# A change to a kernel

A Trainium2 kernel in raw Bass. Each change is traced through the code before it is run; then its result is given, and at the end why.

## The inputs

From the reference program:

~~~python
D_MODEL = 1024
BATCH = 1
SEQ = 512
DEPTH = 1
HEAD_DIM = 64
NSA_HEADS = 8
NSA_GROUPS = 2
NSA_HPG = NSA_HEADS // NSA_GROUPS
CMP_LEN = 32
CMP_STRIDE = 16
CMP_HIDDEN = 2 * HEAD_DIM
SLC_BLOCK = 64
SLC_TOPN = 8
WINDOW = 256
FORCE_BONUS = 1.0e4
DIFF_HEADS = 4
FOX_HEADS = 8
N_BRANCH = 3
BRANCH_WIDTH = 512
D_FF = 2816
CONV_W = 3
Q_BLOCK = 128
EPS = 1e-6
NEG = -1.0e30
NSA_Q = NSA_HEADS * HEAD_DIM
NSA_KV = 3 * 2 * NSA_GROUPS * HEAD_DIM
NSA_GATE = 3 * NSA_HEADS
DIFF_Q = DIFF_HEADS * 2 * HEAD_DIM
DIFF_K = DIFF_HEADS * 2 * HEAD_DIM
DIFF_V = DIFF_HEADS * 2 * HEAD_DIM
FOX_Q = FOX_HEADS * HEAD_DIM
FOX_K = FOX_HEADS * HEAD_DIM
FOX_V = FOX_HEADS * HEAD_DIM
FOX_F = FOX_HEADS
MERGE_G = N_BRANCH * D_MODEL
IN_SIZES = (NSA_Q, NSA_KV, NSA_GATE, DIFF_Q, DIFF_K, DIFF_V, FOX_Q, FOX_K, FOX_V, FOX_F, MERGE_G)
D_IN = NSA_Q + NSA_KV + NSA_GATE + DIFF_Q + DIFF_K + DIFF_V + FOX_Q + FOX_K + FOX_V + FOX_F + MERGE_G
kernel_name = "hybrid_nsa_diff_fox_convffn"
def setup_inputs(seed: int = 0) -> dict:
    key = jax.random.key(seed)
    ks = jax.random.split(key, 24)
    f32 = jnp.float32
    n = lambda k, shape, scale: (jax.random.normal(k, shape, f32) * scale)
    gain = lambda k, shape: 1.0 + 0.02 * jax.random.normal(k, shape, f32)
    L, hd = CMP_LEN, HEAD_DIM
    return {
        "x": jax.random.normal(ks[0], (BATCH, SEQ, D_MODEL), f32),
        "attn_norm_g": gain(ks[1], (DEPTH, D_MODEL)),
        "w_in": n(ks[2], (DEPTH, D_MODEL, D_IN), D_MODEL ** -0.5),
        "nsa_q_g": gain(ks[3], (DEPTH, hd)),
        "nsa_k_g": gain(ks[4], (DEPTH, 3, hd)),
        "cmp_pe": n(ks[5], (DEPTH, 2, L, hd), 0.02),
        "cmp_w1": n(ks[6], (DEPTH, 2, L * hd, CMP_HIDDEN), (L * hd) ** -0.5),
        "cmp_w2": n(ks[7], (DEPTH, 2, CMP_HIDDEN, hd), CMP_HIDDEN ** -0.5),
        "diff_q_g": gain(ks[8], (DEPTH, hd)),
        "diff_k_g": gain(ks[9], (DEPTH, hd)),
        "diff_lam": n(ks[10], (DEPTH, 4, hd), 0.1),
        "diff_subln_g": gain(ks[11], (DEPTH, 2 * hd)),
        "fox_q_g": gain(ks[12], (DEPTH, hd)),
        "fox_k_g": gain(ks[13], (DEPTH, hd)),
        "fox_b": jax.random.uniform(ks[14], (DEPTH, FOX_HEADS), f32, 1.0, 4.0),
        "w_br": n(ks[15], (DEPTH, N_BRANCH, BRANCH_WIDTH, D_MODEL), BRANCH_WIDTH ** -0.5),
        "w_o": n(ks[16], (DEPTH, D_MODEL, D_MODEL), D_MODEL ** -0.5),
        "ffn_norm_g": gain(ks[17], (DEPTH, D_MODEL)),
        "w_up": n(ks[18], (DEPTH, D_MODEL, 2 * D_FF), D_MODEL ** -0.5),
        "conv_w": n(ks[19], (DEPTH, CONV_W, D_FF), CONV_W ** -0.5),
        "conv_b": n(ks[20], (DEPTH, D_FF), 0.02),
        "w_down": n(ks[21], (DEPTH, D_FF, D_MODEL), D_FF ** -0.5),
    }
def setup_inputs(seed=0):
    import zlib
    import numpy as np
    out = dict(_drawn_inputs(seed))
    spreads = {}
    factors = {'attn_norm_g': 3.057,
     'nsa_q_g': 8.0,
     'nsa_k_g': 8.0,
     'cmp_pe': 8.0,
     'diff_q_g': 7.556,
     'diff_k_g': 6.541,
     'diff_subln_g': 6.041,
     'fox_q_g': 8.0,
     'fox_k_g': 8.0,
     'ffn_norm_g': 3.997,
     'conv_b': 5.638}
    for name, (base, spread) in spreads.items():
        noise = np.random.default_rng([zlib.crc32(name.encode()), seed]).standard_normal(out[name].shape)
        drawn = base * np.exp(spread * noise) if base else spread * noise
        out[name] = __import__('jax').numpy.asarray(drawn.astype(out[name].dtype))
    for name, factor in factors.items():
        out[name] = (out[name] * factor).astype(out[name].dtype)
    return out
~~~

## The kernel

This version passes the check below. Parts that the changes do not touch are left out, as marked.

~~~python
import concourse.bass as bass
from concourse import mybir
from contextlib import ExitStack
import math
P = 128
S = 512
D = 1024
HD = 64
TT = S // P
KD = D // P
D_FF = 2816
NF = D_FF // P
# ... lines 13 to 20 left out
C_SUBLN = C_CONVB + NF
C_QG = C_SUBLN + 1
C_KG = C_QG + 3
C_PE = C_KG + 5
C_LAM = C_PE + 32
C_FOXB = C_LAM + 4 * HD
C_END = C_FOXB + 8
K_ID, K_D, K_W, K_M, K_DC, K_SEL, K_VALID, K_U = 0, 128, 640, 1152, 1280, 1408, 2432, 2433
K_END = 3329
NSA, DIFF, FOX = 0, 1, 2
# ... lines 31 to 43 left out
N_DOWN = NF // 2
# ... lines 45 to 47 left out
SLOPES8 = [2.0 ** -(h + 1) for h in range(8)]
# ... lines 49 to 54 left out
def span(u):
    kind, h, c, i = u
    s0 = max(0, i - 2) * P if kind == "win" else 0
    return s0, (i + 1) * P - s0
# ... lines 59 to 65 left out
def attention_events(m):
# ... lines 67 to 69 left out
    at = {}
    def put(j, *event):
        at.setdefault(j, []).append(event)
# ... lines 73 to 100 left out
    for q in range(U):
        if has_pv(m, q):
            put(q + 1, "C", q)
            put(q + t_lag, "A", q)
            put(q + t_lag + (1 if m == FOX and q % TT == 0 and q else 0), "E", q)
# ... lines 106 to 111 stand in the diff
        if h % 2:
            put(last + o_lag + 2, "OS", h // 2)
# ... lines 114 to 126 stand in the diff
        b = BI[(m, "gate1")]
# ... lines 128 to 133 stand in the diff
    return first + out
def build(nc, x, wblk, w1, w2, params, consts, out):
    f32, f32r = mybir.dt.float32, mybir.dt.float32r
    ACT, ALU, AX = mybir.ActivationFunctionType, mybir.AluOpType, mybir.AxisListType
    KB = 1024
    place, results = {}, [0] * 8
    def plan(key, bank):
        place[key] = (bank, results[bank])
        results[bank] += 1
    turn = 0
    def plan_t(key):
        nonlocal turn
        plan(key, 4 + turn % 2)
        turn += 1
# ... lines 148 to 156 left out
    for m in (NSA, DIFF, FOX):
# ... lines 158 to 177 left out
        for e in EVENTS[m]:
# ... lines 179 to 187 left out
                        spare = 1 - f // GATE_STEPS % 2
            elif e[0] == "A":
# ... lines 190 to 195 stand in the diff
                plan((e[0], e[1]), spare)
            elif e[0] == "OT":
# ... lines 198 to 213 left out
    with ExitStack() as ctx:
        base = -(-nc.sbuf_base // 64) * 64
        used = [0]
        def at(name, shape, dt, off):
            size = 4
            for s in shape[1:]:
                size *= s
            used[0] = max(used[0], off + size)
            return nc.alloc_sbuf_tensor_at(name, shape, dt, offset=base + off)
# ... lines 223 to 227 left out
        RX = (32 + 8 * (RING + 2)) * KB
        x0 = at("x0", [P, TT, D], f32, RX)
        nrm = [at(f"nrm{i}", [P, TT, S], f32, RX + 8 * KB * i) for i in range(2)]
        prob = at("prob", [P, 6, S], f32, RX)
# ... lines 232 to 234 left out
        RA = RX + 16 * KB
        stage = at("stage", [P, K_U], f32, RA)
        xn0 = at("xn0", [P, TT, D], f32, RA + 16 * KB)
        q_hl = at("q_hl", [P, 8, S], f32r, RA)
        k_hh = at("k_hh", [P, 8, S], f32r, RA + 16 * KB)
        k_ll = at("k_ll", [P, 8, S], f32r, RA + 32 * KB)
# ... lines 241 to 245 left out
        biasC = at("biasC", [P, TT, 8, 32], f32r, RA + 24 * KB)
# ... lines 247 to 250 left out
        RM = RA + 72 * KB
        cx = at("cx", [P, 2, S], f32, RM)
        cpe = at("cpe", [P, 2, 16, 2, 32], f32, RM + 4 * KB)
        pc = at("pc", [P, 2, 2, 4, 32], f32, RM)
# ... lines 255 to 259 left out
        kc_hh = at("kc_hh", [P, 2, 32], f32r, RM + 14 * KB)
        kc_l = at("kc_l", [P, 2, 2, 32], f32r, RM + 14 * KB + 512)
# ... lines 262 to 272 stand in the diff
        pt_l = at("pt_l", [P, 1920], f32r, RX + 6 * KB + 512)
        otmp = at("otmp", [HD, S], f32, RX + 14 * KB)
        osum = at("osum", [P, S], f32, RC + 15 * KB)
        v_hl = [at(f"v_hl{t}", [P, 8, 2, HD], f32r, RA + ((88 + 4 * t) if t < 3 else 48) * KB) for t in range(TT)]
        prob_f = [at(f"prob_f{n}", [P, P * (n + 1)], f32, off) for n, off in enumerate((RA + 54 * KB, RA + 54 * KB + 512, RA + 52 * KB + 512, RC + 13 * KB))]
        fT = at("fT", [P, S], f32r, RC + 17 * KB)
# ... lines 279 to 287 left out
        RK = RC + 19 * KB
        ident = at("ident", [P, P], f32, RK)
        identr = at("identr", [P, P], f32r, RK + 512)
        par = at("par", [P, C_END], f32, RK + KB)
        RS = RK + KB + -(-4 * C_END // 32) * 32
        so = [RS]
        def small(name, shape, dt=f32):
            t = at(name, shape, dt, so[0])
            n = 4
            for s in shape[1:]:
                n *= s
            so[0] += -(-n // 32) * 32
            return t
# ... lines 301 to 308 left out
        nmx = small("nmx", [P, 64])
        lsum = small("lsum", [P, 64])
# ... lines 311 to 321 left out
        lprod = small("lprod", [P, 2, HD])
        lamt = small("lamt", [P, 2])
# ... lines 324 to 329 stand in the diff
        ps = [ctx.enter_context(nc.psum_tensor(f"ps{i}", [P, S], f32)) for i in range(8)]
        def sem(name):
            return ctx.enter_context(nc.semaphore(name))
        psum_full = [sem(f"psum_full{i}") for i in range(8)]
        psum_free = [sem(f"psum_free{i}") for i in range(8)]
# ... lines 335 to 340 left out
        id_in, par_in, const_in, cw_in, h_in = (sem(n) for n in ("id_in", "par_in", "const_in", "cw_in", "h_in"))
# ... lines 342 to 351 left out
        xn_ready = sem("xn_ready")
        hi_taken = sem("hi_taken")
# ... lines 354 to 360 stand in the diff
        const_ready = sem("const_ready")
        k_zero = sem("k_zero")
        k_twice = sem("k_twice")
        v_hi, rl_ready, p_scaled, pt_hi, o_low, oT_lo = (sem(n) for n in ("v_hi", "rl_ready", "p_scaled", "pt_hi", "o_low", "oT_lo"))
        mean_ready, guess_ready, sub_rstd, pool_link = (sem(n) for n in ("mean_ready", "guess_ready", "sub_rstd", "pool_link"))
# ... lines 366 to 377 left out
        def free(eng, key):
            b, r = place[key]
            eng.wait_ge(psum_free[b], r + 1)
        def full(eng, key):
            b, r = place[key]
            eng.wait_ge(psum_full[b], r + 1)
# ... lines 384 to 406 left out
        def bank(key):
            return ps[place[key][0]]
        hi_order = [("N", 0, k) for k in range(KD)]
        for m in (NSA, DIFF, FOX):
            for name in PROJ[m]:
                hi_order += [("T", m, name, c) for c in T_CHUNKS.get(name, [])]
                if name == "nq":
                    hi_order[-2:-2] = [("KCT",), ("F",)]
# ... lines 415 to 424 stand in the diff
        rs_order += [(n, r) for n in ("fq", "fk") for r in range(2)] + [("N", 1)]
        rs_at = {k: n + TT for n, k in enumerate(rs_order)}
        def operands(m, u):
            kind, h, c, i = u
# ... lines 429 to 434 left out
        def unit_no(m, j):
            return sum(len(units_of(q)) for q in range(m)) + j
# ... lines 437 to 442 left out
        def v_cols(u):
            kind, h, c, i = u
# ... lines 445 to 484 left out
        def _(act):
            links = [0]
            def link(ins):
                links[0] += 1
                ins.then_inc(act_link, 1)
                act.wait_ge(act_link, links[0])
# ... lines 491 to 501 left out
            def take_hi(key, dst, src, scale):
                full(act, key)
                nc.scalar.activation(dst, src, ACT.Copy, scale=scale).then_inc(hi_taken, 1)
# ... lines 505 to 508 left out
            def post(m, name):
# ... lines 510 to 531 left out
                elif name == "dv":
                    for t in range(TT):
                        key = ("P", m, name, t)
                        full(act, key)
                        nc.scalar.activation(V[:, t, :], bank(key)[:, :], ACT.Copy).then_inc(psum_free[place[key][0]], 1)
            def post_t(m, name, chunks=()):
                if name == "small":
                    act.wait_ge(const_ready, 1)
                    free(act, ("ST",))
                    nc.scalar.activation(gsm[:, :, :], smallt[:, :, 0:24], ACT.Exp, scale=-1.0).then_inc(small_a, 1)
                    act.wait_ge(small_v, 1)
                    link(nc.scalar.activation(lf1[:, :, :], logf[:, :, :], ACT.Abs))
                    link(nc.scalar.activation(lf1[:, :, :], lf1[:, :, :], ACT.Exp, scale=-1.0))
                    nc.scalar.activation(lf2[:, :, :], lf1[:, :, :], ACT.Ln, bias=1.0).then_inc(small_a, 1)
# ... lines 546 to 561 stand in the diff
                            ins = nc.scalar.activation(k_hh[home, 2 * (chunk - 4) + e, :], src, ACT.Copy, scale=gain)
                    ins.then_inc(hi_taken, 1)
            def compression(part):
                if part == 0:
                    full(act, ("H", 0))
                    b = place[("H", 0)][0]
                    nc.scalar.activation(chid[:, 0, 0:64], ps[b][:, 0:64], ACT.Gelu_apprx_tanh).then_inc(psum_free[b], 1)
# ... lines 569 to 573 left out
                    ins.then_inc(psum_free[b], 1)
                    nc.scalar.preload_act_table_set(LN_EXP)
                elif part == 1:
                    full(act, ("KC",))
                    nc.scalar.activation(ksq[:, :], bank(("KC",))[0:HD, 0:HD], ACT.Square).then_inc(ksq_ready, 1)
                    act.wait_ge(kss_ready, 1)
                    inv_rms(rstd[0:HD, 0:1], kss[:, :], HD)
# ... lines 581 to 587 stand in the diff
                act.wait_ge(x_sums, t + 1)
                link(nc.scalar.activation(lnv[:, t:t + 1], ss[:, t:t + 1], ACT.Ln, scale=1.0 / D, bias=epsc[:, :]))
                nc.scalar.activation(rstd[:, t:t + 1], lnv[:, t:t + 1], ACT.Exp, scale=-0.5).then_inc(rstd_ready, 1)
            for t in range(TT):
                act.wait_ge(x_in[t], 16)
                nc.scalar.activation(xn0[:, t, 0:S], x0[:, t, 0:S], ACT.Square, accum_out=xss[:, t, 0:1]).then_inc(xsq_a, 1)
# ... lines 594 to 602 left out
            for m in (NSA, DIFF, FOX):
                units = units_of(m)
                if m > NSA:
                    nc.scalar.preload_act_table_set(LN_EXP)
                if m == NSA:
# ... lines 608 to 610 left out
                    nc.scalar.activation(smT[:, :], ps[b][0:32, :], ACT.Copy).then_inc(psum_free[b], 1)
                    split(BI[(m, "nq1")])
                    post_t(m, "small")
                    split(BI[(m, "sw0")])
                    compression(0)
# ... lines 616 to 621 stand in the diff
                    post_t(m, "nq", (2, 3))
                else:
# ... lines 624 to 635 left out
                for e in EVENTS[m]:
                    what, j = e[0], e[1] if len(e) > 1 else None
                    if what == "T":
# ... lines 639 to 649 stand in the diff
                        full(act, ("A", m, j))
# ... lines 651 to 656 stand in the diff
                            free(act, ("OH", j - 1))
                        nc.scalar.activation(otmp[:, :], bank(("OH", j))[64:128, :], ACT.Copy).then_inc(o_low, 1)
                    elif what == "OS":
                        free(act, ("OH", 2 * j + 1))
                        nc.scalar.activation(oT_h[:, j, :], osum[:, :], ACT.Copy).then_inc(oT_hi, 1)
                    elif what == "E" and pv_index(m, j) % 2 == 1:
                        s0, n = span(units[j])
# ... lines 664 to 666 left out
                    elif what == "G":
                        for f in range(e[1], e[2]):
                            if (f + 1) % GATE_STEPS == 0:
# ... lines 670 to 673 left out
                                b = place[("G", m, c)][0]
                                nc.scalar.activation(gate[:, c, :], ps[b][:, :], ACT.Tanh, scale=0.5).then_inc(psum_free[b], 1)
# ... lines 676 to 694 stand in the diff
                        b = place[("OT", m, j)][0]
                        full(act, ("OT", m, j))
                        nc.scalar.activation(oT_h[:, :, j * P:(j + 1) * P], ps[b][:, :].rearrange("p (k t) -> p k t", k=4), ACT.Copy,
                                             scale=par[:, C_SUBLN:C_SUBLN + 1] if m == DIFF else 1.0).then_inc(oT_hi, 1)
# ... lines 699 to 708 left out
            def squares(n):
                for t in range(TT):
                    nc.scalar.activation(sq[:, 0, :], hid[:, t, n * S:(n + 1) * S], ACT.Square,
                                         accum_out=sst[:, t, n:n + 1]).then_inc(sst_ready, 1)
# ... lines 713 to 748 left out
        def _(dve):
            links = [0]
            def link(ins):
                links[0] += 1
                ins.then_inc(dve_link, 1)
                dve.wait_ge(dve_link, links[0])
# ... lines 755 to 765 left out
            def take_lo(key, dst, hi, src, scale):
                dve.wait_ge(hi_taken, hi_at[key])
                b = place[key][0]
                nc.vector.scalar_tensor_tensor(dst, src, scale, hi.bitcast(f32), ALU.mult, ALU.subtract).then_inc(psum_free[b], 1)
            def post(m, name):
# ... lines 771 to 800 left out
                elif name == "cmp":
                    for kv in range(2):
# ... lines 803 to 813 left out
                        for g in range(2):
                            pairs = cx[:, g, :].rearrange("p (n r two) -> p two r n", r=8, two=2)[:, 0]
                            for r in range(2):
                                c0 = C_PE + 16 * kv + 8 * r
# ... lines 818 to 821 left out
            def post_t(m, name, chunks=()):
                if name == "small":
# ... lines 824 to 828 left out
                    fb = par[:, C_FOXB:C_FOXB + 8].unsqueeze(1).to_broadcast([P, TT, 8])
# ... lines 830 to 833 left out
                    nc.vector.tensor_reduce(lamt[:, :], lprod[:, :, :], AX.X, ALU.add).then_inc(small_v, 1)
# ... lines 835 to 838 left out
                    link(nc.vector.tensor_scalar(lf1[:, :, :], logf[:, :, :], 0.0, None, ALU.min))
                    nc.vector.tensor_tensor(logf[:, :, :], lf1[:, :, :], lf2[:, :, :], ALU.subtract).then_inc(small_v, 1)
# ... lines 841 to 851 stand in the diff
                        home, other = slice(64 * e, 64 * e + 64), slice(64 - 64 * e, 128 - 64 * e)
                        if chunk < 4:
                            hi = q_hl[home, q_slot(m, 2 * chunk + e), :]
                            lows = [q_hl[other, q_slot(m, 2 * chunk + e), :]]
                        else:
                            n = 2 * (chunk - 4) + e
# ... lines 858 to 864 stand in the diff
                    dve.wait_ge(ksq_ready, 1)
                    nc.vector.tensor_reduce(kss[:, :], ksq[:, :], AX.X, ALU.add).then_inc(kss_ready, 1)
# ... lines 867 to 871 left out
                    ins.then_inc(psum_free[b], 1)
# ... lines 873 to 875 left out
                    nc.vector.tensor_scalar(ktok[:, 1, :], ps[b][0:HD, 0:HD], rstd[0:HD, 0:1], None, ALU.mult).then_inc(psum_free[b], 1)
                elif part == 2:
                    dve.wait_ge(hi_taken, hi_at[("KCT",)])
                    for e in range(2):
                        home = slice(64 * e, 64 * e + 64)
                        src = bank(("KCT",))[home, 0:64].rearrange("p (g n) -> p g n", g=2)
                        ins = nc.vector.scalar_tensor_tensor(kc_l[home, :, e, :], src, par[home, C_KG:C_KG + 1], kc_hh[home, :, :].bitcast(f32),
                                                             ALU.mult, ALU.subtract)
# ... lines 884 to 891 stand in the diff
                for half in range(2):
                    cols = slice(half * S, half * S + S)
                    nc.vector.tensor_scalar(xn0[:, t, cols], x0[:, t, cols], rstd[:, t:t + 1], None, ALU.mult).then_inc(xn_ready, 1)
            for t in range(TT):
                dve.wait_ge(x_in[t], 16)
                nc.vector.scalar_tensor_tensor(xn0[:, t, S:D], x0[:, t, S:D], 1.0, x0[:, t, S:D], ALU.mult, ALU.mult,
                                               accum_out=xss[:, t, 1:2]).then_inc(xsq_v, 1)
                dve.wait_ge(xsq_a, t + 1)
                dve.wait_ge(xsq_v, t + 1)
                nc.vector.tensor_tensor(ss[:, t:t + 1], xss[:, t, 0:1], xss[:, t, 1:2], ALU.add).then_inc(x_sums, 1)
                if t > 0:
# ... lines 903 to 909 stand in the diff
                    split(0, k // 2)
                take_lo(("N", 0, k), aT_l[:, k, :], aT_h[:, k, :], bank(("N", 0, k))[:, :], par[:, C_ATTN + k:C_ATTN + k + 1])
            split(1)
            for m in (NSA, DIFF, FOX):
                units = units_of(m)
                if m == NSA:
# ... lines 916 to 918 left out
                    post_t(m, "small")
                    split(BI[(m, "sw0")])
# ... lines 921 to 926 stand in the diff
                    post_t(m, "nq", (2, 3))
                else:
# ... lines 929 to 940 left out
                for e in EVENTS[m]:
# ... lines 942 to 944 left out
                    if what in ("S", "C", "A", "E", "O"):
                        kind, h, c, i = units[j]
# ... lines 947 to 957 stand in the diff
                            link(nc.vector.tensor_scalar(dst, prob[:, (j - 1) % 4, 0:n], rl[:, j - 1:j], None, ALU.mult))
                            nc.vector.scalar_tensor_tensor(dst, prob[:, j % 4, 0:n], coef[:, j:j + 1], dst, ALU.mult, ALU.add).then_inc(comb_ready, 1)
# ... lines 960 to 985 left out
                    elif what == "O":
                        b = place[("O", m, j)][0]
                        full(dve, ("O", m, j))
                        dst = otok[:, i % 2, h * HD:(h + 1) * HD]
                        if m == NSA:
                            free(dve, ("OC", i) if kind == "slc" else ("O", m, j - 1))
                            nc.vector.scalar_tensor_tensor(dst, ps[b][:, 0:HD], coef[:, j:j + 1], dst, ALU.mult, ALU.add).then_inc(psum_free[b], 1)
                        else:
                            nc.vector.tensor_copy(otok[:, i % 2, h * P:(h + 1) * P], ps[b][:, 0:P]).then_inc(psum_free[b], 1)
                    elif what == "WL":
                        split(j, e[2])
                    elif what == "SC":
                        full(dve, ("SC", j))
# ... lines 999 to 1006 stand in the diff
                        link(nc.vector.tensor_reduce(csum[:, :], pv, AX.X, ALU.add))
                        link(nc.vector.reciprocal(crl[:, :], csum[:, :]))
# ... lines 1009 to 1012 left out
                        nc.vector.tensor_tensor(pv, pv, ccoef[:, :].unsqueeze(2).to_broadcast([P, 8, 32]), ALU.mult).then_inc(pc_ready, 1)
# ... lines 1014 to 1083 left out
            for i in range(N_UP):
# ... lines 1085 to 1105 left out
                for c in range(2):
                    dve.wait_ge(act_hi, 2 * i + (c + 1))
                    nc.vector.tensor_tensor(actT_l[:, 2 * i + c, :], av[:, c, :], actT_h[:, 2 * i + c, :].bitcast(f32),
                                            ALU.subtract).then_inc(act_lo, 1)
# ... lines 1110 to 1112 left out
            for d in range(KD):
                t, cols = d // 2, slice(d % 2 * S, d % 2 * S + S)
                full(dve, ("Y", d))
                nc.vector.tensor_tensor(outt[:, t, cols], bank(("Y", d))[:, :], hid[:, t, cols], ALU.add).then_inc(out_ready, 1)
# ... lines 1117 to 1122 stand in the diff
            nc.gpsimd.tensor_copy(identr[:, :], stage[:, K_ID:K_ID + P])
            nc.gpsimd.tensor_copy(distD[:, :], stage[:, K_D:K_D + S])
# ... lines 1125 to 1137 stand in the diff
            for m in (DIFF, FOX):
                for c in range(4):
                    pool.wait_ge(hi_taken, hi_at[("T", m, PROJ[m][1], c)])
                    nc.gpsimd.tensor_copy(k_hh[64:128, 2 * c, :], k_hh[0:64, 2 * c, :])
                    nc.gpsimd.tensor_copy(k_hh[0:64, 2 * c + 1, :], k_hh[64:128, 2 * c + 1, :]).then_inc(k_twice, 1)
                for j in range(TT * 8 if m == FOX else 0):
                    p = prob_f[j % TT]
# ... lines 1145 to 1154 stand in the diff
                    plink(nc.gpsimd.tensor_scalar(smean[:, :], hss[:, i, 0:4], 1.0 / P, EPS, ALU.mult, ALU.add))
                    nc.gpsimd.tensor_scalar(slog[:, :], smean[:, :].bitcast(mybir.dt.int32), 127.0 * 2 ** 23, None, ALU.subtract).then_inc(mean_ready, 1)
# ... lines 1157 to 1177 left out
        def _(pe):
            def begin(key):
                b, r = place[key]
                if r:
                    pe.wait_ge(psum_free[b], r)
                return ps[b]
            def done(key, ins):
                ins.then_inc(psum_full[place[key][0]], 1)
# ... lines 1186 to 1257 left out
            for m in (NSA, DIFF, FOX):
# ... lines 1259 to 1303 left out
                def scores(j):
                    u = units[j]
                    kind, h, c, i = u
                    s0, n = span(u)
# ... lines 1308 to 1324 stand in the diff
                    v0, vw = v_cols(u)
                    free(pe, ("A", m, q))
# ... lines 1327 to 1361 left out
                for e in EVENTS[m]:
# ... lines 1363 to 1378 left out
                    elif what == "A":
                        if m == DIFF:
                            pe.wait_ge(comb_ready, j // 2 + 1)
# ... lines 1382 to 1391 stand in the diff
                        values(j)
                    elif what == "SC":
                        rows = slice(j * P, (j + 1) * P)
                        if j == 0:
                            pe.wait_ge(const_ready, 1)
# ... lines 1397 to 1402 left out
                        for h in range(8):
                            dst = bk[:, 32 * h:32 * h + 32]
# ... lines 1405 to 1499 left out
            def down(n):
# ... lines 1501 to 1505 left out
                for d in range(KD):
                    if first:
                        begin(("Y", d))
                    rows, cols = slice(d // 2 * P, d // 2 * P + P), slice(d % 2 * S, d % 2 * S + S)
# ... lines 1510 to 1519 left out
def pack_params(np, a):
# ... lines 1521 to 1526 left out
    rows = [np.broadcast_to(v.reshape(1, -1), (P, v.size)) for v in (a["diff_lam"][0], a["fox_b"][0])]
    gains = [a["nsa_q_g"][0], a["diff_q_g"][0], a["fox_q_g"][0], a["nsa_k_g"][0, 0], a["nsa_k_g"][0, 1], a["nsa_k_g"][0, 2],
             a["diff_k_g"][0], a["fox_k_g"][0]]
    parts = [cols(a["attn_norm_g"][0]), cols(a["ffn_norm_g"][0]), conv, cols(a["conv_b"][0]), cols(a["diff_subln_g"][0])]
    out = np.concatenate(parts + [twice(g) for g in gains] + pe + rows, axis=1)
# ... lines 1532 to 1552 stand in the diff
def pack_weights(np, a):
    w_in, w_br, w_o, w_up, w_down = (a[n][0] for n in ("w_in", "w_br", "w_o", "w_up", "w_down"))
    col = {"nq": 0, "cmp": 512, "sw": 768, "ngate": 1280, "dq": 1304, "dk": 1816, "dv": 2328,
# ... lines 1556 to 1582 left out
def kernel(**inputs):
# ... lines 1584 to 1596 left out
    args = [nc.dram_tensor(n, v.shape, mybir.dt.from_np(v.dtype), kind="ExternalInput").ap() for n, v in arrays.items()]
    args.append(nc.dram_tensor("out", (1, S, D), mybir.dt.float32, kind="ExternalOutput").ap())
# ... lines 1599 to 1601 left out
~~~

## The check

Each version is built for the chip and then run in the instruction-level simulator with its race detector on. The run must end, and the outputs must be finite and agree with the reference within bounds. A version can fail by a data race, a semaphore race, a deadlock, NaN or inf, wrong values, a read of memory that it has not written, or a refusal by the build. The simulator fills memory that was never written with NaN and refuses most reads of bytes that still belong to an earlier tile. The race detector takes semaphore waits and drains, with what follows from them, as order. Queue order serves between TensorE's matmuls and transposes, except in the row-tile case below; on another engine it does not order a compute instruction's write after an earlier compute instruction's read, whatever the distance. It also counts as data races, when nothing orders them, two engines on one PSUM bank and 32-partition quadrant, reads included; two matmuls from different row tiles of one tiling mode into one bank and quadrant; and two Pool instructions in which different Q7 cores both read or both write the same 16 partitions, the cores being counted from each operand's start partition. A wait on an engine's compute instruction covers its earlier compute instructions. Most reads of SBUF or PSUM bytes last written under another tensor's name are refused, padding included.

## Change 1, to the kernel above

~~~diff
--- before.py
+++ after.py
@@ -106,6 +106,8 @@
             if m != FOX:
                 put(q + o_lag, "O", q)
     for h in range(8 if m == FOX else 0):
+        if h:
+            put(TT * h - 2, "FB", h)
         last = TT * h + TT - 1
         put(last + o_lag, "VH", h)
         put(last + o_lag + 1, "OH", h)
@@ -114,13 +116,15 @@
     for i in range(TT if m != FOX else 0):
         last = per * (i + 1) - 1 + o_lag
         if m == DIFF:
-            put(last, "SUB", i)
-            put(last + (5 if i < TT - 1 else 1), "SUN", i)
+            put(last, "SUQ", i)
+            put(last + (1 if i < TT - 1 else 0), "SUB", i)
+            put(last + (3 if i < TT - 1 else 1), "SUG", i)
+            put(last + (6 if i < TT - 1 else 1), "SUN", i)
             if i < TT - 1:
-                put(last + 7, "OT", i)
+                put(last + 8, "OT", i)
         elif i < TT - 1:
             put(last + 1, "OT", i)
-    order = {k: n for n, k in enumerate(("S", "C", "CN", "TC", "OC", "G", "SC", "VH", "OH", "OS", "A", "E", "O", "SUB", "SUN", "OT", "WL", "W"))}
+    order = {k: n for n, k in enumerate(("S", "C", "CN", "TC", "OC", "G", "SC", "FB", "VH", "OH", "OS", "A", "E", "O", "SUQ", "SUB", "SUG", "SUN", "OT", "WL", "W"))}
     out = [e for j in sorted(at) for e in sorted(at[j], key=lambda e: order[e[0]])]
     first = [("G", 0, HEAD_FILL[m])]
     if m == NSA:
@@ -128,6 +132,7 @@
         first = [("G", 0, 8), ("SC", 0), ("W", b, 0), ("G", 8, 16), ("CN", 0), ("WL", b, 0), ("W", b, 1), ("G", 16, 24), ("T", 0), ("WL", b, 1),
                  ("W", b, 2), ("G", 24, 28), ("TC", 0), ("G", 28, 32), ("T", 1), ("WL", b, 2), ("W", b, 3), ("OC", 0), ("WL", b, 3), ("G", 32, head)]
     if m == FOX:
+        first.append(("FB", 0))
         out += [("G", FILL - tail, FILL), ("W", BI[(m, "gate3")] + 2, None), ("WL", BI[(m, "gate3")] + 2, None)]
     else:
         out += [("P", 0), ("OT", TT - 1), ("P", 1)]
@@ -190,6 +195,10 @@
                 plan_t(("A", m, e[1]))
             elif e[0] == "O":
                 plan(("O", m, e[1]), 2 + pv_index(m, e[1]) % 2)
+            elif e[0] == "FB" and e[1] == 0:
+                plan_t(("FB", 0))
+            elif e[0] == "FB":
+                plan(("FB", e[1]), 2 + e[1] % 2)
             elif e[0] == "VH":
                 plan(("OH", e[1]), 2 + e[1] % 2)
             elif e[0] in ("SC", "TC", "OC"):
@@ -262,11 +271,10 @@
         vblk = at("vblk", [P, 4, HD], f32, RM + 15 * KB)
         sq = at("sq", [P, 2, S], f32, RA + 88 * KB)
         RC = RA + 92 * KB
-        slopeI = at("slopeI", [P, 8, P], f32r, RC)
-        distD = at("distD", [P, S], f32r, RC + 4 * KB)
-        distW = at("distW", [P, S], f32r, RC + 6 * KB)
+        fb = at("fb", [P, 2, S], f32, RC + 9 * KB)
+        distD = at("distD", [P, S], f32, RC + 4 * KB)
+        distW = at("distW", [P, S], f32, RC + 6 * KB)
         causal = at("causal", [P, P], f32r, RC + 8 * KB)
-        sel = at("sel", [P, 8, P], f32r, RC + 9 * KB)
         later = at("later", [P, 896], f32, RC + 13 * KB)
         otok = at("otok", [P, 2, S], f32, RC + 13 * KB)
         pt_h = at("pt_h", [P, 1920], f32r, RX)
@@ -324,6 +332,9 @@
         lame = small("lame", [P, 2])
         neglam = small("neglam", [P, 1])
         valid = small("valid", [P, 1])
+        q_gain = small("q_gain", [P, 9])
+        slope_c = small("slope_c", [P, 8])
+        sel = small("sel", [P, 8], f32r)
         kss = small("kss", [HD, 1])
         smean, slog, sy, st = (small(n, [P, 4]) for n in ("smean", "slog", "sy", "st"))
         assert base + used[0] <= nc.sbuf_usable_end, (base + used[0], nc.sbuf_usable_end)
@@ -354,7 +365,8 @@
         sq_ready = sem("sq_ready")
         hss_ready = sem("hss_ready")
         rstd_ready = sem("rstd_ready")
-        max_ready = sem("max_ready")
+        exp_done = sem("exp_done")
+        gain_ready, pc_scaled = sem("gain_ready"), sem("pc_scaled")
         comb_ready = sem("comb_ready")
         cexp_ready = sem("cexp_ready")
         small_v, small_a = sem("small_v"), sem("small_a")
@@ -415,10 +427,21 @@
         hi_order += [("N", 1, k) for k in range(KD)]
         hi_at = {k: n + 1 for n, k in enumerate(hi_order)}
         QK_CHUNK = {"nq": 0, "sw": 4, "dq": 0, "dk": 4, "fq": 0, "fk": 4}
-        def gain_at(name, c):
-            if name == "sw":
-                return C_KG + 1 + c // 2
-            return {"nq": C_QG, "dq": C_QG + 1, "dk": C_KG + 3, "fq": C_QG + 2, "fk": C_KG + 4}[name]
+        def gain_of(name, c, rows=slice(0, P)):
+            if name[1] == "q":
+                n = {"nq": c, "dq": 4 + c, "fq": 8}[name]
+                return q_gain[rows, n:n + 1]
+            n = {"sw": C_KG + 1 + c // 2, "dk": C_KG + 3, "fk": C_KG + 4}[name]
+            return par[rows, n:n + 1]
+        def bias_of(m, u):
+            kind, h, c, i = u
+            s0, n = span(u)
+            if m == FOX:
+                return fb[:, h % 2, 0:n], 1.0
+            c0 = 384 - P * i + s0
+            return (distW if kind == "win" else distD)[:, c0:c0 + n], SLOPES8[h if m == NSA else 2 * h + 1]
+        def scores_at(m, j, n):
+            return prob_f[j % TT][:, 0:n] if m == FOX else prob[:, j % 4, 0:n]
         NORM_JOBS = [(m, n) for m in (NSA, DIFF, FOX) for n in PROJ[m] if n in T_CHUNKS]
         NORMS = [n for m, n in NORM_JOBS]
         rs_order = [("N", 0), ("nq", 0), ("nq", 1), ("KC",)] + [(n, r) for n in ("sw", "dq", "dk") for r in range(2)]
@@ -546,16 +569,15 @@
                     act.wait_ge(small_v, 3)
                     nc.scalar.activation(lame[:, :], lamt[:, :], ACT.Exp).then_inc(small_a, 1)
                 for c in chunks:
-                    g = gain_at(name, c)
                     chunk = QK_CHUNK[name] + c
                     key = ("T", m, name, c)
                     if name == "sw":
-                        take_hi(key, k_hh[:, chunk - 4, :], bank(key)[:, :], par[:, g:g + 1])
+                        take_hi(key, k_hh[:, chunk - 4, :], bank(key)[:, :], gain_of(name, c))
                         continue
                     full(act, key)
                     for e in range(2):
                         home = slice(64 * e, 64 * e + 64)
-                        src, gain = bank(key)[home, :], par[home, g:g + 1]
+                        src, gain = bank(key)[home, :], gain_of(name, c, home)
                         if chunk < 4:
                             ins = nc.scalar.activation(q_hl[home, q_slot(m, 2 * chunk + e), :], src, ACT.Copy, scale=gain)
                         else:
@@ -581,7 +603,7 @@
                 elif part == 2:
                     take_hi(("KCT",), kc_hh[:, :, :], bank(("KCT",))[:, 0:64].rearrange("p (g n) -> p g n", g=2), par[:, C_KG:C_KG + 1])
                     full(act, ("F",))
-                    nc.scalar.activation(fT[0:8, :], bank(("F",))[0:8, :], ACT.Copy, scale=-1.0).then_inc(hi_taken, 1)
+                    nc.scalar.activation(fT[0:8, :], bank(("F",))[0:8, :], ACT.Copy).then_inc(hi_taken, 1)
             nc.scalar.preload_act_table_set(LN_EXP)
             act.wait_ge(eps_set, 1)
             def x_rstd(t):
@@ -616,6 +638,7 @@
                     post(m, "nq")
                     split(BI[(m, "sw1")])
                     compression(1)
+                    act.wait_ge(gain_ready, 1)
                     post_t(m, "nq", (0, 1))
                     compression(2)
                     split(BI[(m, "gate0")])
@@ -639,11 +662,10 @@
                         post_t(m, PROJ[m][-1], (2 * j, 2 * j + 1))
                     if what == "S":
                         s0, n = span(units[j])
-                        b = place[("S", m, j)][0]
-                        act.wait_ge(max_ready, unit_no(m, j) + 1)
-                        dst = prob_f[j % TT][:, 0:n] if m == FOX else prob[:, j % 4, 0:n]
-                        nc.scalar.activation(dst, ps[b][:, 0:n], ACT.Exp, bias=nmx[:, j:j + 1],
-                                             accum_out=lsum[:, j:j + 1]).then_inc(psum_free[b], 1)
+                        free(act, ("S", m, j))
+                        p = scores_at(m, j, n)
+                        nc.scalar.activation(p, p, ACT.Exp, scale=-1.0, bias=nmx[:, j:j + 1],
+                                             accum_out=lsum[:, j:j + 1]).then_inc(exp_done, 1)
                     elif what == "E" and m == FOX:
                         s0, n = span(units[j])
                         b = place[("A", m, j)][0]
@@ -651,6 +673,12 @@
                         if j >= TT:
                             full(act, ("OH", j // TT - 1))
                         nc.scalar.activation(pt_view(pt_h, j % TT), by_key(ps[b], n), ACT.Copy).then_inc(pt_hi, 1)
+                    elif what == "FB":
+                        full(act, ("FB", j))
+                        if j > 1:
+                            free(act, ("S", FOX, TT * (j - 1) - 1))
+                        b = place[("FB", j)][0]
+                        nc.scalar.activation(fb[:, j % 2, :], ps[b][:, :], ACT.Copy).then_inc(psum_free[b], 1)
                     elif what == "OH":
                         full(act, ("OH", j))
                         if j > 0:
@@ -676,19 +704,19 @@
                     elif what == "W":
                         split(j, e[2])
                     elif what == "SC":
-                        free(act, ("SC", j))
-                        nc.scalar.activation(pc[:, j % 2], pc[:, j % 2], ACT.Exp).then_inc(cexp_ready, 1)
+                        act.wait_ge(pc_scaled, j + 1)
+                        nc.scalar.activation(pc[:, j % 2], pc[:, j % 2], ACT.Exp, scale=-1.0).then_inc(cexp_ready, 1)
                     elif what == "TC":
                         b = place[("TC", j)][0]
                         full(act, ("TC", j))
                         nc.scalar.activation(pcT[:, :, :], ps[b][:, 0:256].rearrange("p (e t) -> p e t", e=2),
                                              ACT.Copy).then_inc(psum_free[b], 1)
-                    elif what == "SUB":
+                    elif what == "SUQ":
                         last = len(units) // TT * (j + 1) - 1
                         free(act, ("O", m, last - 2))
                         free(act, ("O", m, last))
                         nc.scalar.activation(sq[:, 0, :], otok[:, j % 2, :], ACT.Square).then_inc(sub_sq, 1)
-                    elif what == "SUN":
+                    elif what == "SUG":
                         act.wait_ge(mean_ready, j + 1)
                         nc.scalar.activation(sy[:, :], slog[:, :], ACT.Exp, scale=-0.5 * math.log(2.0) / 2 ** 23).then_inc(guess_ready, 1)
                     elif what == "OT":
@@ -841,11 +869,10 @@
                     dve.wait_ge(small_a, 3)
                     link(nc.vector.scalar_tensor_tensor(neglam[:, :], lame[:, 1:2], -LAM_INIT, lame[:, 0:1], ALU.add, ALU.subtract))
                 for c in chunks:
-                    g = gain_at(name, c)
                     chunk = QK_CHUNK[name] + c
                     key = ("T", m, name, c)
                     if name == "sw":
-                        take_lo(key, k_ll[:, chunk - 4, :], k_hh[:, chunk - 4, :], bank(key)[:, :], par[:, g:g + 1])
+                        take_lo(key, k_ll[:, chunk - 4, :], k_hh[:, chunk - 4, :], bank(key)[:, :], gain_of(name, c))
                         continue
                     dve.wait_ge(hi_taken, hi_at[key])
                     for e in range(2):
@@ -858,7 +885,7 @@
                             hi = k_hh[home, n, :]
                             lows = [k_ll[home, n, :]]
                         for dst in lows:
-                            ins = nc.vector.scalar_tensor_tensor(dst, bank(key)[home, :], par[home, g:g + 1], hi.bitcast(f32), ALU.mult, ALU.subtract)
+                            ins = nc.vector.scalar_tensor_tensor(dst, bank(key)[home, :], gain_of(name, c, home), hi.bitcast(f32), ALU.mult, ALU.subtract)
                     ins.then_inc(psum_free[place[key][0]], 1)
             def compression(part):
                 if part == 1:
@@ -884,8 +911,7 @@
                     ins.then_inc(psum_free[place[("KCT",)][0]], 1)
                     dve.wait_ge(hi_taken, hi_at[("F",)])
                     b = place[("F",)][0]
-                    nc.vector.scalar_tensor_tensor(fT[32:40, :], ps[b][0:8, :], -1.0, fT[0:8, :].bitcast(f32), ALU.mult,
-                                                   ALU.subtract).then_inc(psum_free[b], 1)
+                    nc.vector.tensor_tensor(fT[32:40, :], ps[b][0:8, :], fT[0:8, :].bitcast(f32), ALU.subtract).then_inc(psum_free[b], 1)
             nc.vector.memset(epsc[:, :], EPS).then_inc(eps_set, 1)
             def x_scale(t):
                 dve.wait_ge(rstd_ready, t + 1)
@@ -903,7 +929,6 @@
                     x_scale(t - 1)
             x_scale(TT - 1)
             dve.wait_ge(par_in, 16)
-            link(nc.vector.tensor_scalar(par[:, C_QG:C_QG + 3], par[:, C_QG:C_QG + 3], HD ** -0.5, None, ALU.mult))
             link(nc.vector.tensor_scalar(par[:, C_SUBLN:C_SUBLN + 1], par[:, C_SUBLN:C_SUBLN + 1], 1.0 - LAM_INIT, None, ALU.mult))
             for k in range(KD):
                 if k % 2 == 0:
@@ -921,6 +946,7 @@
                     post(m, "nq")
                     split(BI[(m, "sw1")])
                     compression(1)
+                    dve.wait_ge(gain_ready, 1)
                     post_t(m, "nq", (0, 1))
                     compression(2)
                     split(BI[(m, "gate0")])
@@ -947,11 +973,19 @@
                         s0, n = span(units[j])
                     if what == "S":
                         full(dve, ("S", m, j))
-                        nc.vector.tensor_reduce(nmx[:, j:j + 1], bank(("S", m, j))[:, 0:n], AX.X, ALU.max, negate=True).then_inc(max_ready, 1)
+                        if m == FOX and j % TT == 0:
+                            free(dve, ("FB", h))
+                        if j >= 4 and m == DIFF:
+                            dve.wait_ge(comb_ready, j // 2 - 1)
+                        elif j >= 4:
+                            full(dve, ("A", m, j - 4))
+                        bias, slope = bias_of(m, units[j])
+                        b = place[("S", m, j)][0]
+                        nc.vector.tensor_tensor_reduce(scores_at(m, j, n), ps[b][:, 0:n], bias, slope, 3e38, ALU.add, ALU.min,
+                                                       nmx[:, j:j + 1]).then_inc(psum_free[b], 1)
                     elif what == "C":
-                        free(dve, ("S", m, j))
+                        dve.wait_ge(exp_done, unit_no(m, j) + 1)
                         if m == DIFF:
-                            free(dve, ("S", m, j - 1))
                             link(nc.vector.reciprocal(rl[:, j - 1:j + 1], lsum[:, j - 1:j + 1]))
                             link(nc.vector.tensor_scalar(coef[:, j:j + 1], rl[:, j:j + 1], neglam[:, 0:1], None, ALU.mult))
                             dst = prob[:, 4 + (j // 2) % 2, 0:n]
@@ -999,8 +1033,11 @@
                         b = place[("SC", j)][0]
                         src = ps[b][:, 0:256].rearrange("p (a e n) -> p e a n", a=4, e=2)
                         cm = cmx[:, :].rearrange("p (e a) -> p e a", e=2)
-                        link(nc.vector.tensor_reduce(cm, src, AX.X, ALU.max))
+                        link(nc.vector.tensor_reduce(cm, src, AX.X, ALU.min))
                         nc.vector.tensor_tensor(pc[:, j % 2], src, cm.unsqueeze(3).to_broadcast([P, 2, 4, 32]), ALU.subtract).then_inc(psum_free[b], 1)
+                        free(dve, ("SC", j))
+                        pv = pc[:, j % 2].rearrange("p e a n -> p (e a) n")
+                        nc.vector.tensor_tensor(pv, pv, slope_c[:, :].unsqueeze(2).to_broadcast([P, 8, 32]), ALU.mult).then_inc(pc_scaled, 1)
                     elif what == "CN":
                         dve.wait_ge(cexp_ready, j + 1)
                         pv = pc[:, j % 2].rearrange("p e a n -> p (e a) n")
@@ -1117,6 +1154,20 @@
         @block.gpsimd
         def _(pool):
             plinks = [0]
+            def plink(ins):
+                plinks[0] += 1
+                ins.then_inc(pool_link, 1)
+                pool.wait_ge(pool_link, plinks[0])
+            pool.wait_ge(par_in, 16)
+            for h in range(8):
+                home, c = slice(64 * (h % 2), 64 * (h % 2) + 64), h // 2
+                plink(nc.gpsimd.tensor_scalar(q_gain[home, c:c + 1], par[home, C_QG:C_QG + 1], -HD ** -0.5 / SLOPES8[h], None, ALU.mult))
+            for h in range(4):
+                nc.gpsimd.tensor_scalar(q_gain[:, 4 + h:5 + h], par[:, C_QG + 1:C_QG + 2], -HD ** -0.5 / SLOPES8[2 * h + 1], None, ALU.mult)
+            for e in range(2):
+                for a in range(4):
+                    nc.gpsimd.memset(slope_c[:, 4 * e + a:4 * e + a + 1], SLOPES8[2 * a + e])
+            nc.gpsimd.tensor_scalar(q_gain[:, 8:9], par[:, C_QG + 2:C_QG + 3], -HD ** -0.5, None, ALU.mult).then_inc(gain_ready, 1)
             pool.wait_ge(const_in, 32)
             full(pool, ("N", 0, KD - 1))
             nc.gpsimd.tensor_copy(valid[:, :], stage[:, K_VALID:K_VALID + 1])
@@ -1125,13 +1176,10 @@
             nc.gpsimd.tensor_copy(distW[:, :], stage[:, K_W:K_W + S])
             nc.gpsimd.tensor_copy(causal[:, :], stage[:, K_M:K_M + P])
             for h in range(8):
-                nc.gpsimd.tensor_scalar(biasC[:, :, h, :], stage[:, K_DC:K_DC + P].rearrange("p (t n) -> p t n", t=TT), SLOPES8[h], None, ALU.mult)
+                nc.gpsimd.tensor_copy(biasC[:, :, h, :], stage[:, K_DC:K_DC + P].rearrange("p (t n) -> p t n", t=TT))
             nc.gpsimd.memset(kc_l[:, :, :, :].bitcast(f32), 0.0)
-            nc.gpsimd.tensor_copy(sel[:, :, :].rearrange("p h n -> p (h n)"), stage[:, K_SEL:K_SEL + 1024])
-            nc.gpsimd.memset(fT[:, :].bitcast(f32), 0.0)
-            for h in range(8):
-                ins = nc.gpsimd.tensor_scalar(slopeI[:, h, :], stage[:, K_ID:K_ID + P], SLOPES8[h], None, ALU.mult)
-            ins.then_inc(const_ready, 1)
+            nc.gpsimd.tensor_copy(sel[:, :], stage[:, K_SEL:K_SEL + 8])
+            nc.gpsimd.memset(fT[:, :].bitcast(f32), 0.0).then_inc(const_ready, 1)
             full(pool, ("S", NSA, len(units_of(NSA)) - 1))
             nc.gpsimd.memset(k_ll[64:128, 0:8:2, :].bitcast(f32), 0.0)
             nc.gpsimd.memset(k_ll[0:64, 1:8:2, :].bitcast(f32), 0.0).then_inc(k_zero, 1)
@@ -1145,10 +1193,6 @@
                     pool.wait_ge(rl_ready, j + 1)
                     nc.gpsimd.tensor_scalar(p[:, :], p[:, :], rl[:, j:j + 1], None, ALU.mult).then_inc(p_scaled, 1)
                 for i in range(TT if m == DIFF else 0):
-                    def plink(ins):
-                        plinks[0] += 1
-                        ins.then_inc(pool_link, 1)
-                        pool.wait_ge(pool_link, plinks[0])
                     pool.wait_ge(sub_sums, i + 1)
                     if i > 0:
                         pool.wait_ge(sub_ready, i)
@@ -1308,17 +1352,12 @@
                     qh, kh = operands(m, u)
                     bk = begin(("S", m, j))
                     dst = bk[:, 0:n]
-                    if kind == "fox":
-                        nc.tensor.matmul(dst, sel[:, h, :], fT[:, 0:n], start=True, stop=False)
-                        nc.tensor.matmul(bk[:, n - P:n], identr[:, :], causal[:, :], start=False, stop=False)
-                    else:
-                        dist = distW if kind == "win" else distD
-                        sl = h if kind != "diff" else 2 * h + 1
-                        c0 = 384 - P * i + s0
-                        nc.tensor.matmul(dst, slopeI[:, sl, :], dist[:, c0:c0 + n], start=True, stop=False)
                     t = slice(i * P, (i + 1) * P)
-                    nc.tensor.matmul(dst, q_hl[:, qh, t], k_hh[:, kh, s0:s0 + n], start=False, stop=False)
-                    done(("S", m, j), nc.tensor.matmul(dst, q_hl[:, qh, t], k_ll[:, kh, s0:s0 + n], start=False, stop=True))
+                    nc.tensor.matmul(dst, q_hl[:, qh, t], k_hh[:, kh, s0:s0 + n], start=True, stop=False)
+                    ins = nc.tensor.matmul(dst, q_hl[:, qh, t], k_ll[:, kh, s0:s0 + n], start=False, stop=m != FOX)
+                    if m == FOX:
+                        ins = nc.tensor.matmul(bk[:, n - P:n], identr[:, :], causal[:, :], start=False, stop=True)
+                    done(("S", m, j), ins)
                 def values(q):
                     u = units[q]
                     s0, n = span(u)
@@ -1382,10 +1421,13 @@
                         elif m == FOX:
                             pe.wait_ge(p_scaled, j + 1)
                         else:
-                            free(pe, ("S", m, j))
+                            pe.wait_ge(exp_done, unit_no(m, j) + 1)
                         s0, n = span(units[j])
                         p = prob_f[j % TT] if m == FOX else prob[:, 4 + (j // 2) % 2 if m == DIFF else j % 4, :]
                         transposes(("A", m, j), [p[:, kb * P:(kb + 1) * P] for kb in range(n // P)])
+                    elif what == "FB":
+                        bk = begin(("FB", j))
+                        done(("FB", j), nc.tensor.matmul(bk[:, :], sel[:, j:j + 1].to_broadcast([P, P]), fT[:, :], start=True, stop=True))
                     elif what == "VH":
                         head_values(j)
                     elif what == "O":
@@ -1532,21 +1574,20 @@
     assert out.shape == (P, C_END)
     return np.ascontiguousarray(out)
 def pack_constants(np):
-    far = -1e30
+    far = 1e30
     c = np.zeros((P, K_END), np.float32)
     p = np.arange(P)[:, None]
     col = np.arange(S)[None, :]
     c[:, K_ID:K_ID + P] = np.eye(P)
     dist = 384 + p - col
-    c[:, K_D:K_D + S] = np.where(dist >= 0, -dist, far)
-    c[:, K_W:K_W + S] = np.where((dist >= 0) & (dist < 256), -dist, far)
+    c[:, K_D:K_D + S] = np.where(dist >= 0, dist, far)
+    c[:, K_W:K_W + S] = np.where((dist >= 0) & (dist < 256), dist, far)
     c[:, K_M:K_M + P] = np.where(np.arange(P)[None, :] <= p, 0.0, far)
     for i in range(TT):
         dc = i * P + p - (16 * np.arange(32)[None, :] + 31)
-        c[:, K_DC + 32 * i:K_DC + 32 * i + 32] = np.where(dc >= 0, -dc, far)
+        c[:, K_DC + 32 * i:K_DC + 32 * i + 32] = np.where(dc >= 0, dc, far)
     for h in range(8):
-        c[h, K_SEL + P * h:K_SEL + P * (h + 1)] = 1.0
-        c[32 + h, K_SEL + P * h:K_SEL + P * (h + 1)] = 1.0
+        c[h, K_SEL + h] = c[32 + h, K_SEL + h] = 1.0
     c[:, K_U:K_U + 896] = np.arange(896)[None, :] - 384 >= p
     c[:, K_VALID] = np.arange(P) >= 31
     return c
~~~

### Trace

1. Hunks in order.
- Events: `FB` (FOX) added; DIFF's `SUB`/`SUN` become `SUQ`, `SUB`, `SUG`, `SUN`; `OT` goes to last+8.
- Planning: `FB` 0 takes a bank from `plan_t` (4/5), later ones bank 2 + h%2.
- SBUF: `slopeI` and the wide `sel` go; `fb` takes RC+9..13 KiB; `distD`, `distW` become f32; `q_gain`, `slope_c`, `sel` are small tiles.
- Semaphores: `max_ready` becomes `exp_done`; `gain_ready`, `pc_scaled` are new.
- Helpers `gain_of`, `bias_of`, `scores_at`; ACT, DVE, Pool and PE follow them; constants change sign.

2. Sign of the scores. Q is scaled by `-HD ** -0.5 / SLOPES8[h]`, so PSUM holds -qk/slope. DVE adds dist, multiplies by slope and reduces with `ALU.min`: out = slope·dist - qk = -score, and nmx = -max. ACT computes exp(-out + nmx) = exp(score - max). Masked entries are about +1e30·slope, so exp gives 0; initial 3e38 exceeds every entry. The diagonal is always open. Signs agree.

3. Does each head get its own slope? NSA h=5 goes to rows 64:128, column 2; `post_t` uses chunk c=2, e=1, which is head 5. DIFF head h uses column 4+h with SLOPES8[2h+1], as does `bias_of`. `slope_c[4e+a]` holds SLOPES8[2a+e]; SC's source is "(a e n)", head 2a+e. FOX column 8 has no slope and `bias_of` returns 1.0. All match. Slopes are powers of two, so scaling costs no bits.

4. Distances: win i=3 has s0=128, n=384, c0=128, ending at 512; diag i=0 has c0=384, n=128. In bounds.

5. FOX: fT previously held -F, now +F in rows 0:8, and `fT[32:40]` = ps - hi, the low part. `sel` has ones at rows h and 32+h; fT's other rows are zeroed before `const_ready`, which ACT awaits before writing. FB's product is +F_k in every row, the negated bias; F_i drops out in softmax. `causal` now adds +1e30. Correct.

6. Is a FOX group ending in a matmul on `bk[:, n - P:n]` sound? The first has start over 0:n; the second accumulates over all; the third adds to the last 128 columns. The PSUM page says the last flag has no observable effect, and DVE waits for the third matmul's increment. The sum is whole.

7. Operands of `tensor_tensor_reduce`: one PSUM input, one SBUF input, output and accumulator in SBUF. This stays within the VectorE limit of one PSUM tensor input. The builder's argument order is not printed.

8. Reuse of score slots. NSA/FOX: S(4) waits `full(dve, ("A", m, 0))`, so PE has read slot 0. DIFF: S(4) waits comb_ready ≥ 1, S(5) ≥ 1, S(6) ≥ 2; pair p's combine raises it to p+1, and units 4, 5 replace pair 0. Can DVE wait on itself? C of unit 1 is at slot 2, ahead of S(4) provided S(j) sits at slot j; that line is left out. FOX n = 128(i+1) fits `prob_f[i]`.

9. In-place exp: ACT waits `free(act, ("S", m, j))`, raised by DVE's write. C waits exp_done ≥ unit_no+1; DIFF's wait on j covers ACT's j-1. PE's NSA transposes also wait exp_done. FOX transposes wait p_scaled, which follows C. Every printed place that used the old free as "exp done" was moved.

10. First DVE write of `prob_f[3]` over `otok` in FOX: it follows `full(dve, ("S", FOX, 3))`, and PE issued DIFF's OT transposes earlier; that wait covers them. ACT's square of otok precedes the SUB/SUN chain that feeds OT.

11. `fb` reuse. FB(h), h>1, waits `free(act, ("S", FOX, 4(h-1)-1))`: for h=2 unit 3, the last of head 0; for h=7 unit 23, the last of head 5. DVE waits free of FB at j%4==0. Both directions are ordered.

12. Could FB deadlock on bank 2/3? FB(h) is at slot 4h-2, OH(h-2)'s values at 4h-5+o_lag. If those values came earlier by one slot (o_lag 2), PE would wait for OH's release while ACT sits in FB ahead of its OH event. o_lag is left out. The printed extra slot on E for q%4==0 suggests more: E(4h) at 4h+t_lag+1 must come after VH(h-1) at 4h-1+o_lag, and it needed shifting, so o_lag is about t_lag+2, at least 3. Then FB precedes OH(h-2), the bank's predecessor is OH(h-4), long released. No cycle appears.

13. FB(0): PE's earlier FOX T results in that bank are released in `post_t` before events; ACT and DVE reach it. fT's DVE low write releases F's bank, which later results there wait on.

14. Semaphore counts in banks 2/3: each result gives one release, FB's from ACT, and `begin` waits for the previous one. No wait can be met by another's increment.

15. Pool: q_gain ops alternate start partitions 0 and 64, where Q7 cores differ. Each of the eight is followed by `plink`'s wait, so the full-width ops after them are ordered. `plinks` continues across DIFF. Pool reads C_QG columns; DVE writes only C_SUBLN, another column, and its old C_QG scaling is removed. ACT and DVE wait gain_ready before use; slope_c is earlier on Pool and so covered.

16. distD on DVE: PE waited const_ready before SC(0), DVE waits full of S. `sel` on PE: the same wait.

17. SC: the subtract raises psum_free; `free(dve, ("SC", j))` orders the multiply after it; ACT waits pc_scaled ≥ j+1. All-masked rows give 0·slope, exp 1, later zeroed by `valid` as before. Finite.

18. DIFF norm: SUQ(i+1) at slot last+8 waits for O's release, which DVE issues after SUB(i) at last+1, so `sq` is safe. OT(i) at last+8 = 8(i+2)-1+o_lag; the first O of i+2 is at 8(i+2)+1+o_lag, after it on PE. At the last i, SUQ then SUB, SUG then SUN keep producer order.

19. Broadcast stationary `sel[:, j:j+1].to_broadcast([P, P])`: element step 0, 128 columns, f32r written by Pool as f32r. The Trainium skill does not say a zero step is refused. The small tiles grow by 64+32+32 bytes; the total is left out.

20. Weighing: no fault follows from printed lines. The riskiest new access is ACT's rewrite of `fb` under DVE's reads, closed by `free(act, ("S", FOX, TT * (j - 1) - 1))`. Residual doubt lies in later FFN tenants of RC, the o_lag value and the zero-step stationary. The version is expected to pass.

Verdict before the run: it passes the check (chance of passing: 75 in 100).

### Result

The version passed the check.

## Why change 1 passed

A near version failed with a data race:

~~~text
RaceCondition: Single-core race (core 0)
WRITE(fb_93) without proper synchronization with prior op READ(v_hl1_105) which is DVE instruction #783, but this WRITE is only synchronized with DVE instructions through #779.
Prior Instruction I-3171 : DVE TensorTensor wait:S[v_hi]>=2 out=[dt.float32r@v_hl1_105_set+64:[[1024, 128], [128, 8], [1, 64]]] in=[dt.float32@ps7_set:[[512, 128], [1, 512]], dt.float32@v_hl1_105_set:[[1024, 128], [128, 8], [1, 64]]] op=AluOpType.subtract  update:S[psum_free7]++1
[cut]
~~~

From that version to this one:

~~~diff
--- before.py
+++ after.py
@@ -272,9 +272,8 @@
         sq = at("sq", [P, 2, S], f32, RA + 88 * KB)
         RC = RA + 92 * KB
-        fb = at("fb", [P, 2, S], f32, RC)
+        fb = at("fb", [P, 2, S], f32, RC + 9 * KB)
         distD = at("distD", [P, S], f32, RC + 4 * KB)
         distW = at("distW", [P, S], f32, RC + 6 * KB)
         causal = at("causal", [P, P], f32r, RC + 8 * KB)
-        sel = at("sel", [P, 8, P], f32r, RC + 9 * KB)
         later = at("later", [P, 896], f32, RC + 13 * KB)
         otok = at("otok", [P, 2, S], f32, RC + 13 * KB)
@@ -336,4 +335,5 @@
         q_gain = small("q_gain", [P, 9])
         slope_c = small("slope_c", [P, 8])
+        sel = small("sel", [P, 8], f32r)
         kss = small("kss", [HD, 1])
         smean, slog, sy, st = (small(n, [P, 4]) for n in ("smean", "slog", "sy", "st"))
@@ -1179,5 +1179,5 @@
                 nc.gpsimd.tensor_copy(biasC[:, :, h, :], stage[:, K_DC:K_DC + P].rearrange("p (t n) -> p t n", t=TT))
             nc.gpsimd.memset(kc_l[:, :, :, :].bitcast(f32), 0.0)
-            nc.gpsimd.tensor_copy(sel[:, :, :].rearrange("p h n -> p (h n)"), stage[:, K_SEL:K_SEL + 1024])
+            nc.gpsimd.tensor_copy(sel[:, :], stage[:, K_SEL:K_SEL + 8])
             nc.gpsimd.memset(fT[:, :].bitcast(f32), 0.0).then_inc(const_ready, 1)
             full(pool, ("S", NSA, len(units_of(NSA)) - 1))
@@ -1428,5 +1428,5 @@
                     elif what == "FB":
                         bk = begin(("FB", j))
-                        done(("FB", j), nc.tensor.matmul(bk[:, :], sel[:, j, :], fT[:, :], start=True, stop=True))
+                        done(("FB", j), nc.tensor.matmul(bk[:, :], sel[:, j:j + 1].to_broadcast([P, P]), fT[:, :], start=True, stop=True))
                     elif what == "VH":
                         head_values(j)
@@ -1588,6 +1588,5 @@
         c[:, K_DC + 32 * i:K_DC + 32 * i + 32] = np.where(dc >= 0, dc, far)
     for h in range(8):
-        c[h, K_SEL + P * h:K_SEL + P * (h + 1)] = 1.0
-        c[32 + h, K_SEL + P * h:K_SEL + P * (h + 1)] = 1.0
+        c[h, K_SEL + h] = c[32 + h, K_SEL + h] = 1.0
     c[:, K_U:K_U + 896] = np.arange(896)[None, :] - 384 >= p
     c[:, K_VALID] = np.arange(P) >= 31
~~~

The placement of `fb` is where this could most easily have broken. FOX writes `fb` head by head while its value tiles are live, so the two must not share bytes. `v_hl` puts tile 1 at RA + 92 KiB, which is `RC`, and at 8·2·64·4 bytes it fills RC to RC + 4 KiB. Tile 2 fills RC + 4 to RC + 8.

The near version had `fb` at `RC`, also 4 KiB, exactly on tile 1. Its message reports the write of `fb_93` against the DVE subtract reading `v_hl1_105`: that read is DVE #783, while the write was ordered only after DVE through #779. The rule, from the message and the check, is that two compute instructions on shared bytes, one of them writing, need a wait or an explicit drain, or what follows from them, to order them, except between TensorE's matmuls and transposes, the row-tile case apart. A wait alone would not have served, since FOX's value products likely still need tile 1.

Here `fb = at("fb", [P, 2, S], f32, RC + 9 * KB)` fills RC + 9 to RC + 13. It clears both `v_hl` tiles, `causal` (ending at RC + 8.5) and `prob_f[3]` (starting at RC + 13). The room exists because the 4 KiB `sel` became eight columns in a small tile. Within `fb`, `free(act, ("S", FOX, TT * (j - 1) - 1))` orders each reuse after the last read.

The trace in hindsight. The forecast was right, but no step decided the real risk. Step 1 records that `fb` takes RC + 9 to RC + 13, yet no step sets that against `v_hl`. Step 20 names reuse inside `fb`, and of the layout it leaves open only "later FFN tenants of RC", beside `o_lag` and the zero-step stationary. Steps 2 to 6 and 11 do close the arithmetic and the reuse.

Step 12 is false in part: "the bank's predecessor is OH(h-4)" holds only for h from 4 to 7; for h = 1 to 3 there is no such result, and for h = 3 it is FB(1).

Steps 8, 12, 13 and 17 leaned on left-out lines, and 12 on a guessed `o_lag`. The pass settles the feared deadlock and the zero-step stationary for this check; the latter on a chip is not run.

To carry over. When a buffer is added at a hand-computed offset, list by byte range every tile live in the same phase, including those placed from another base name, as `v_hl` from `RA` lands on `RC`, before checking its semaphores.
